# Transformer block mixing differential attention and RWKV-style recurrent heads, prompt plus decode

A Trainium2 kernel in Tile, and a series of changes to it. Each change is traced through the code, then its result is given.

The tokens are split into a first half of 544 columns (512 prompt tokens and 32 decode tokens) and a second half of 512, and 16 units, eight per half, each project one attention head and one pair of recurrent heads. `proj` runs TensorE over 16 contraction tiles with weights and activations split into high and low parts, summing three products in PSUM. Between matmuls, `pump` steps generator streams that do rotary embedding, scores, softmax, the recurrent chain and normalisation on TensorE, ScalarE, VectorE and GpSimd, sharing the PSUM banks `am`, `Y`, `sc` and `ch`. Waits on published names, `LAT` delays on an estimated clock and `drain` calls fix the program order. Within that order, tracked dependencies and the slots of each tag order the engines.

## The inputs

The reference program's inputs, by name, type and shape:

~~~text
x_prompt: float32 [1, 1024, 2048]
x_sample: float32 [1, 32, 2048]
cache_attn_k: float32 [1, 1, 256, 8, 2, 64]
cache_attn_v: float32 [1, 1, 256, 8, 128]
state_rwkv_wkv: float32 [1, 1, 16, 64, 64]
state_rwkv_shift: float32 [1, 1, 1, 3200]
norm_g: float32 [1, 2048]
w_in: float32 [1, 2048, 8320]
q_norm_g: float32 [1, 64]
k_norm_g: float32 [1, 64]
lambda_q1: float32 [1, 64]
lambda_k1: float32 [1, 64]
lambda_q2: float32 [1, 64]
lambda_k2: float32 [1, 64]
subln_g: float32 [1, 128]
shift_mu: float32 [1, 3200]
w0: float32 [1, 1024]
w_up: float32 [1, 64, 1024]
a0: float32 [1, 1024]
a_up: float32 [1, 64, 1024]
k_k: float32 [1, 1024]
k_a: float32 [1, 1024]
r_k: float32 [1, 16, 64]
lnx_g: float32 [1, 1024]
lnx_b: float32 [1, 1024]
w_out: float32 [1, 2048, 2048]
~~~

## The kernel

This version passes the check below. Parts that the changes do not touch are left out, as marked.

~~~python
import math
from contextlib import ExitStack
import numpy as np
import concourse.bacc as bacc
import concourse.bass as bass
import concourse.tile as tile
from concourse import mybir
from concourse.bass_utils import run_bass_kernel_spmd
F32 = mybir.dt.float32
F32R = mybir.dt.float32r
AF = mybir.ActivationFunctionType
ALU = mybir.AluOpType
AX = mybir.AxisListType
PSUM = bass.MemoryType.PSUM
DRAM = bass.MemoryType.DRAM
D = 2048
SEQ = 1024
DEC = 32
PAST = 256
KT = D // 128
NH = 8
NP = 8
L = 64
EPS = 1e-6
LNX_EPS = 64e-5
KAPPA = math.exp(-0.5)
LAM_INIT = 0.8 - 0.6 * math.exp(-0.3 * 0)
SCALE = 64 ** -0.5
NEG = -1e30
NA = 544
NB = 512
XORD_A = list(range(256)) + list(range(1024, 1056)) + list(range(256, 512))
LAT = dict(qkA=9500, qkB=2980, vA=5000, vB=9930, finA=4000, finB=4000, sc1A=1400, sc1B=2800, scAA=7000, scAB=3056, sc2A=3181, sc2B=4200, aTA=1500, aTB=2600, smp0A=3600, smp0B=3000, smp1A=9000, smp1B=7243, smp2A=1452, smp2B=1100, decA=3192, decB=6684, rnA=2646, rnB=3000, msA=8290, msB=8364, ms2A=2463, ms2B=1900, bk0A=3000, bk0B=3000, att0A=4044, att0B=1900, am2A=2100, am2B=265, Y2A=1950, Y2B=1950, boA=1350, boB=3075, ttA=25500, ttB=24000, t10A=1000, t10B=1000, c0A=1300, c0B=2447, c1A=2400, c1B=2200, c2A=1800, c2B=1800, c3A=1350, c3B=1500, postA=6000, post3A=8500, postB=4636, dmA=5550, dmB=4110, solveA=31509, solveB=33325, am=1200, Y=2208, scA=5863, sc1=2240, sc2=2872, x0A=1000, x0B=1000, bkA=2463, bkB=2000)
P3B = 3
C_ID, C_MASK, C_ST, C_END = 0, 128, 256, 288
P_NG, P_QG, P_KG, P_SUB, P_MU, P_W0, P_A0, P_KK, P_KA, P_RK, P_LG, P_LB, P_SH, P_END = (
    0, 16, 17, 18, 19, 44, 52, 60, 68, 76, 84, 92, 100, 125)
def build(tc, I, O):
    nc = tc.nc
    V, S, G, PE = nc.vector, nc.scalar, nc.gpsimd, nc.tensor
    ctx = ExitStack()
    sb = ctx.enter_context(tc.tile_pool(name="sb", bufs=1))
    ps = ctx.enter_context(tc.tile_pool(name="ps", bufs=1, space=PSUM))
    dr = ctx.enter_context(tc.tile_pool(name="dr", bufs=1, space=DRAM))
    cnt = [0]
    def T(shape, tag, dt=F32, bufs=1):
        cnt[0] += 1
        return sb.tile(shape, dt, tag=tag, name=f"{tag}_{cnt[0]}", bufs=bufs)
    def PT(tag, bufs, shape=(128, 512)):
        cnt[0] += 1
        return ps.tile(list(shape), F32, tag=tag, name=f"{tag}_{cnt[0]}", bufs=bufs)
    clk = [0.0]
    ready = {"am": 0.0, "Y": 0.0}
    held = {}
    def bank(tag, shape=(128, 512)):
        if tag not in held:
            held[tag] = PT(tag, 1, shape)
        return held[tag]
    def am():
        ready["am"] = None
        return bank("am")
    def ym():
        ready["Y"] = None
        return bank("Y")
    def scores2():
        return bank("sc", (128, 2, 512))
    mode = [(128, 128)]
    def shaped(k, m):
        now = tuple(next(z for z in (32, 64, 128) if x <= z) for x in (k, m))
        if now != mode[0]:
            clk[0] += 95.0
            mode[0] = now
    def mm(out, lhsT, rhs, start=True, stop=True, ways=1):
        n, m = 1, 1
        for d in rhs.shape[1:]:
            n *= d
        for d in lhsT.shape[1:]:
            m *= d
        shaped(lhsT.shape[0], m)
        load = 0.83 * m + 5.0
        clk[0] += (max(0.4375 * n + 6.0, load) if rhs.dtype == F32R else 2 * max(0.84 * n, load)) / ways
        PE.matmul(out, lhsT, rhs, start=start, stop=stop)
    def tr(out, in_, idn):
        shaped(*in_.shape)
        clk[0] += 110.0
        PE.transpose(out, in_, idn)
    def dmq(out, in_):
        if out.dtype == F32R:
            out, in_ = out.bitcast(F32), in_.bitcast(F32)
        nc.sync.dma_start(out, in_)
    class Stream:
        def __init__(self):
            self.q = []
            self.cur = None
            self.at = 0.0
            self.cond = None
            self.am = None
            self.done = set()
        def add(self, name, gen):
            self.q.append((name, gen))
        def due(self):
            if self.cur is None and not self.q or self.cond is not None and not self.cond():
                return None
            return max(self.at, *(ready[a] for a in self.am)) if self.am else self.at
        def run(self):
            c = clk[0]
            while clk[0] == c and self.step():
                pass
# ... lines 109 to 135 left out
    streams = (chs, dns, qks, pos, fis, ats, sms, los)
    def pump():
        for st in streams:
            st.run()
    def drain(st, name):
        while name not in st.done:
            if not st.step():
                pump()
                if not st.step() and name not in st.done:
                    nxt = [t for t in (x.due() for x in streams) if t is not None]
                    if not nxt:
                        raise RuntimeError("waits for what follows it: " + str(name))
                    clk[0] = max(clk[0], min(nxt))
                    pump()
    def dma(out, in_):
        if out.dtype == F32R:
            out, in_ = out.bitcast(F32), in_.bitcast(F32)
        nc.sync.dma_start(out, in_)
# ... lines 154 to 164 left out
    def col(base, i=0):
        return par[:, base + i:base + i + 1]
    rstd = T([128, 4], "rstd")
    def stats_b():
        for i in range(4, 8):
            ss = T([128, 2], "ss", bufs=2)
            for j in range(2):
                xt = T([128, 1024], f"E{j}")
                dma(xt, I["x_prompt"][i * 128:(i + 1) * 128, j * 1024:(j + 1) * 1024])
                S.activation(xt, xt, AF.Square, accum_out=ss[:, j:j + 1])
            V.tensor_tensor(rstd[:, i - 4:i - 3], ss[:, 0:1], ss[:, 1:2], op=ALU.add)
        S.activation(rstd, rstd, AF.Ln, bias=b_eps, scale=1.0 / D)
        S.activation(rstd, rstd, AF.Exp, scale=-0.5)
# ... lines 178 to 185 left out
    mixd = [dr.tile([16, 128, n], F32, name=f"mixd{i}") for i, n in enumerate((NA, NB))]
    kpast = dr.tile([NH, 128, 2, 512], F32R, name="kpast")
    Spast = dr.tile([NP, 128, 64], F32, name="Spast")
    vpast = dr.tile([NH, 128, 512], F32, name="vpast")
    XH = [None] * KT
    XL = [None] * KT
    def split_w(raw):
        wh = T([128, 4, 128], "wh", F32R, bufs=3)
        wl = T([128, 4, 128], "wl", F32R, bufs=3)
        S.copy(wh, raw)
        V.tensor_tensor(wl, raw, wh.bitcast(F32), op=ALU.subtract)
        return wh, wl
    def load_w(wsrc, g, q=nc.gpsimd):
        with tc.high_priority():
            raw = T([128, 4, 128], "wr", bufs=2)
            q.dma_start(raw, wsrc[:, g * 512:(g + 1) * 512].rearrange("p (k f) -> p k f", k=4))
            return split_w(raw)
    def load_w2(wsrc, g):
        with tc.high_priority():
            raw = T([128, 8, 128], "MM", bufs=2)
            nc.gpsimd.dma_start(raw, wsrc[:, g * 512:(g + 2) * 512].rearrange("p (k f) -> p k f", k=8))
            return {g + i: split_w(raw[:, 4 * i:4 * i + 4, :]) for i in range(2)}
    def split_x(k, src, g=None):
        n = src.shape[-1]
        XH[k] = T([128, n], f"xh{k}", F32R)
        XL[k] = T([128, n], f"xl{k}", F32R)
        if g is None:
            S.copy(XH[k], src)
            V.tensor_tensor(XL[k], src, XH[k].bitcast(F32), op=ALU.subtract)
        else:
            S.activation(XH[k], src, AF.Copy, scale=g)
            V.scalar_tensor_tensor(XL[k], src, g, XH[k].bitcast(F32), ALU.mult, ALU.subtract)
    rbs = [None]
    RAW = ["Ks", "Vt", "E0", "E1", "rsg", "AR", "BK", "ms", "UV", "rk", "ca", "MM", "AR", "P3", "v", "rsg"]
    BUFS = dict(AR=2, MM=2, rsg=2, t=4)
# ... lines 221 to 263 left out
    def rb_a():
        ones = T([128, 128], "p3", bufs=P3B)
        V.memset(ones, 1.0)
        rb = T([128, NA], "rb")
        for i, (c0, m) in enumerate(((0, 272), (272, 272))):
            p = (am, ym)[i]()
            mm(p[:, :m], ones, acc[:, c0:c0 + m])
            rsqrt(rb[:, c0:c0 + m], p[:, :m], 1.0 / D, b_eps)
        rbs[0] = rb
    def source(dram, scaled, tags=["t"] * KT, ahead=3):
        n = dram.shape[-1]
        tiles = []
        def load(k):
            if k < KT:
                xr = T([128, n], tags[k], bufs=BUFS.get(tags[k], 1))
                dma(xr, dram[:, k, :] if scaled else dram[k])
                tiles.append(xr)
        def split(k):
            if not k:
                for i in range(ahead):
                    load(i)
            split_x(k, tiles[k], col(P_NG, k) if scaled else None)
            load(k + ahead)
        return split
    def rb_b():
        n = NB
        ones = T([128, 128], "p3", bufs=P3B)
        V.memset(ones, 1.0)
        rb = T([128, n], "rb")
        for j in range(4):
            dg = T([128, 128], "p3", bufs=P3B)
            V.tensor_scalar(dg, ident, rstd[:, j:j + 1], None, ALU.mult)
            p = am()
            mm(p[:, :128], ones, dg)
            S.copy(rb[:, 128 * j:128 * j + 128], p[:, :128])
        rbs[0] = rb
    def normed(out, p, c0, n, blocks=None):
        r = rbs[0][:, c0:c0 + n]
        if blocks:
            p, r = (t.rearrange("p (a b) -> p a b", b=blocks) for t in (p, r))
        V.tensor_tensor(out, p, r, op=ALU.mult)
    def proj(wsrc, chunks, ws=None, nxt=None, pairs=False, banks=None):
        banks = banks or [PT("pj", 3) for _ in chunks]
        if len(chunks) == 2:
            order = [(0, 0), (0, 1), (1, 0), (1, 1), (0, 2), (0, 3), (1, 2), (1, 3)]
        else:
            order = [(0, g) for g in range(4)]
        ws = ws or {}
        for o, (b, g) in enumerate(order):
            if g not in ws:
                if pairs:
                    ws.update(load_w2(wsrc, g))
                else:
                    ws[g] = load_w(wsrc, g)
            wh, wl = ws[g]
            c0, n = chunks[b]
            for k in range(4 * g, 4 * g + 4):
                for m, (w, x) in enumerate(((wh, XH), (wh, XL), (wl, XH))):
                    mm(banks[b][:, :n], w[:, k % 4, :], x[k][:, c0:c0 + n],
                       start=(k == 0 and m == 0), stop=(k == KT - 1 and m == 2))
                if k < KT - 1:
                    if k % 4 == 3 or (k % 2 == 1 and n == 512):
                        pump()
                    else:
                        chs.run()
            if nxt and all(g != h for _, h in order[o + 1:]):
                for k in range(4 * g, 4 * g + 4):
                    nxt(k)
        return [(banks[b], c0, n) for b, (c0, n) in enumerate(chunks)]
    def rsqrt(t, src, scale, bias):
        S.activation(t, src, AF.Ln, bias=bias, scale=scale)
        S.activation(t, t, AF.Exp, scale=-0.5)
    def silu(out, banks):
        tmp = T(list(out.shape), "t", bufs=4)
        for (p, c0, n) in banks:
            normed(out[:, c0:c0 + n], p[:, :n], c0, n)
        S.activation(tmp, out, AF.Exp, scale=-1.0)
        S.activation(tmp, tmp, AF.Ln, bias=b_one)
        S.activation(tmp, tmp, AF.Exp, scale=-1.0)
        V.tensor_tensor(out, out, tmp, op=ALU.mult)
    def halves(n):
        return [(0, n)] if n <= 512 else [(0, n // 2), (n // 2, n - n // 2)]
    low, high = slice(0, 64), slice(64, 128)
    def split(hi, lo, src):
        S.copy(hi, src)
        V.tensor_tensor(lo, src, hi.bitcast(F32), op=ALU.subtract)
    def blocksum(out, hi, lo):
        mm(out, blkr, hi, stop=False)
        mm(out, blkr, lo, start=False)
    def lat(key, half):
        return LAT[key + "AB"[half]]
    def qk_start(which, banks, n):
        t1 = T([128, n], "t", bufs=4)
        t2 = T([128, n], "t", bufs=4)
        for (p, c0, m) in banks:
            normed(t1[:, c0:c0 + m], p[:, :m], c0, m)
        S.activation(t2, t1, AF.Square)
        th = T([128, n], "p3", F32R, bufs=P3B)
        tl = T([128, n], "p3", F32R, bufs=P3B)
        split(th, tl, t2)
        S.activation(t1, t1, AF.Copy, scale=col(P_QG if which == 0 else P_KG))
        t3 = T([128, n], "t", bufs=4)
        for q in range(4):
            dmq(t3[32 * q:32 * q + 32], t1[32 * (q ^ 1):32 * (q ^ 1) + 32])
        return t1, t2, t3, th, tl
    def passed(what, half, h):
        u = 8 * half + h
        return lambda: u == 0 or (what, u - 1) in ats.done
    def qk_task(which, half, h, tiles, st):
        n = (NA, NB)[half]
        t1, t2, t3, th, tl = tiles
        cosT, sinT = ropes[half]
        due = clk[0] + lat("qk", half)
        if which == 0:
            yield passed("scores", half, h)
        yield (max(0, due - clk[0]), "am") if half else (max(0, due - clk[0]), "am", "Y")
        for ((c0, m), bank_) in zip(halves(n), (am, ym)):
            pn = bank_()
            blocksum(pn[:, :m], th[:, c0:c0 + m], tl[:, c0:c0 + m])
            rsqrt(t2[:, c0:c0 + m], pn[:, :m], 1.0 / 64, b_eps)
        V.tensor_tensor(t1, t1, cosT, op=ALU.mult)
        V.tensor_tensor(t3, t3, sinT, op=ALU.mult)
        V.tensor_tensor(t1, t1, t3, op=ALU.add)
        V.tensor_tensor(t1, t1, t2, op=ALU.mult)
        if which == 0:
            Qd = T([128, 2, n], "Qd", F32R)
            Ql = Qlo[:, :, 0:n]
            for c, rows in enumerate((low, high)):
                S.copy(Qd[rows, c, :], t1[rows])
                V.tensor_tensor(Ql[rows, c, :], t1[rows], Qd[rows, c, :].bitcast(F32), op=ALU.subtract)
            dmq(Qd[high, 0, :], Qd[low, 0, :])
            dmq(Qd[low, 1, :], Qd[high, 1, :])
            st.update(Qd=Qd, Ql=Ql)
            if half == 0:
                qb = T([128, 64], "qb")
                G.memset(qb, 0.0)
                for c, rows in enumerate((low, high)):
                    G.tensor_copy(qb[rows, 32 * c:32 * c + 32], t1[rows, 256:288])
                st["qb"] = qb
            return
        Ks = T([128, 2, 1024], "Ks", F32R)
        k0 = 0 if half == 0 else 512
        kl = T([128, n], "t", F32R, bufs=4)
        for c, rows in enumerate((low, high)):
            S.copy(Ks[rows, c, k0:k0 + n], t1[rows])
            V.tensor_tensor(kl[rows], t1[rows], Ks[rows, c, k0:k0 + n].bitcast(F32), op=ALU.subtract)
        dmq(Ks[high, 0, k0:k0 + n], kl[low])
        dmq(Ks[low, 1, k0:k0 + n], kl[high])
        dma(O["kA" if half == 0 else "kB"][h], t1)
        if half == 0:
            ksm = T([128, 32], "kb")
            G.tensor_copy(ksm, t1[:, 256:288])
            st["ksm"] = ksm
            for c in range(2):
                dma(kpast[h][:, c, :].rearrange("p (a b) -> p a b", a=2),
                    Ks[:, c, 0:576].rearrange("p (a b) -> p a b", a=2)[:, :, 0:256])
        else:
            dma(Ks[:, :, 0:512], kpast[h])
        st["Ks"] = Ks
    def v_task(half, h, banks, st):
        n = (NA, NB)[half]
        vT = T([128, n], "t", bufs=4)
        for (p, c0, m) in banks:
            normed(vT[:, c0:c0 + m], p[:, :m], c0, m)
        dma(O["vA" if half == 0 else "vB"][h], vT)
        b0 = 0 if half == 0 else 4
        due = clk[0] + lat("v", half)
        yield passed("values", half, h)
        Vt = T([128, 8, 128], "Vt")
        if half == 1:
            dma(Vt[:, 0:4, :], vpast[h].rearrange("p (a b) -> p a b", a=4))
        yield (max(0, due - clk[0]), "am") if half else (max(0, due - clk[0]), "am", "Y")
        pt = am()
        for j in range(4):
            o = st["offs"][j]
            tr(pt[:, 128 * j:128 * j + 128], vT[:, o:o + 128], ident)
        S.copy(Vt[:, b0:b0 + 4, :], pt.rearrange("p (a b) -> p a b", a=4))
        if half == 0:
            pt = ym()
            tr(pt[0:32, 0:128], vT[:, 256:288], ident)
            S.copy(Vt[0:32, 4, :], pt[0:32, 0:128])
            dma(vpast[h].rearrange("p (a b) -> p a b", a=4), Vt[:, 0:4, :])
        st["Vt"] = Vt
    def att_finish(half, h, name, o_ps, m, il, st, c0):
        oj = T([128, 128], "os", bufs=2)
        S.activation(oj[:m], o_ps, AF.Copy, scale=il)
        sm = T([128, 2], "sm", bufs=4)
        os_ = T([128, 128], "os", bufs=2)
        S.activation(os_[:m], oj[:m], AF.Square, accum_out=sm[:m, 0:1])
        rsqrt(sm[:m, 1:2], sm[:m, 0:1], 1.0 / 128, b_eps[:m])
        S.activation(os_[:m], oj[:m], AF.Copy, scale=sm[:m, 1:2])
        def fin(born):
            yield lambda: "sg" in st
            yield max(0, born + lat("fin", half) - clk[0]), "am"
            pt = am()
            tr(pt[:, 0:m], os_[:m], ident[:m, :m])
            sg = st["sg"]
            V.scalar_tensor_tensor(sg[:, c0:c0 + m], pt[:, 0:m], subg, sg[:, c0:c0 + m],
                                   ALU.mult, ALU.mult)
        fis.add(("fin", half, h, name), fin(clk[0]))
    def sample_task(h, st):
        Et, qb, ksm, Vt = (st[a] for a in ("Et", "qb", "ksm", "Vt"))
        ck = Et[0][:, 512:768]
        dma(ck, I["ckT"][h])
        cv = Et[0][:, 768:1024].rearrange("p (j d) -> p j d", j=2)
        dma(cv, I["cv"][:, h, :].rearrange("(j p) d -> p j d", p=128))
        yield lat("smp0", 0), "am"
        p = am()
        mm(p[0:64, 0:256], qb, ck)
        mm(p[0:64, 256:288], qb, ksm)
        sx = T([64, 4], "sx")
        V.tensor_reduce(sx[:, 0:1], p[0:64, 0:288], AX.X, ALU.max)
        V.tensor_scalar(sx[:, 0:1], sx[:, 0:1], -SCALE, None, ALU.mult)
        es = Et[1][0:64, 512:800]
# ... lines 478 to 481 left out
        V.tensor_scalar(cmb, idst, sx[:, 2:3], lamcol, ALU.mult, ALU.mult)
        yield lat("smp1", 0), "am"
        p = am()
        for j in range(3):
# ... lines 486 to 489 left out
        V.tensor_copy(at[0:32, 2, :], p[0:32, 64:96])
        yield lat("smp2", 0), "am"
        po = am()
        for j in range(3):
            if j < 2:
                mm(po[0:32, :128], at[:, j, :], cv[:, j, :], start=(j == 0), stop=False)
            else:
                mm(po[0:32, :128], at[0:32, 2, :], Vt[0:32, 4, :], start=False)
        att_finish(0, h, 4, po[0:32, :128], 32, 1.0, st, 256)
    def att_task(half, h, st):
        yield lambda: "Vt" in st and "Ks" in st
        Qd, Ql, Ks, Vt, offs = (st[a] for a in ("Qd", "Ql", "Ks", "Vt", "offs"))
        def scores(out, c, qc, segs):
            for (d0, s0, m) in segs:
                mm(out[:, d0:d0 + m], Qd[:, c, qc:qc + 128], Ks[:, c, s0:s0 + m], stop=False)
                mm(out[:, d0:d0 + m], Ql[:, c, qc:qc + 128], Ks[:, c, s0:s0 + m], start=False)
        Et = st["Et"] = [T([128, 1024], "E0"), T([128, 1024], "E1")]
        if half == 0:
            sms.add(("smp", h), sample_task(h, st))
        yield lat("att0", half)
        for j in range(4):
            qt = j + 4 * half
# ... lines 512 to 517 left out
            E = Et
            mx = T([128, 2], "sm", bufs=4)
            l = T([128, 4], "l", bufs=2)
            if half == 0:
                sc = scores2()
                for c in range(2):
                    scores(sc[:, c, :], c, qc, segs)
                V.memset(sc[0:64, :, nk - 64:nk], NEG)
                V.tensor_reduce(mx, sc[:, :, :nk], AX.X, ALU.max)
                V.tensor_scalar(mx, mx, -SCALE, None, ALU.mult)
                for c in range(2):
                    S.activation(E[c][:, :nk], sc[:, c, :nk], AF.Exp, bias=mx[:, c:c + 1],
                                 scale=SCALE, accum_out=l[:, c:c + 1])
                dly = lat("scA", half) + 4.5 * nk
            else:
                for c in range(2):
                    if c:
                        yield lat("sc1", half) + 2 * nk
                    sc = scores2().rearrange("p a b -> p (a b)")
                    scores(sc, c, qc, segs)
                    V.memset(sc[0:64, nk - 64:nk], NEG)
                    V.tensor_reduce(mx[:, c:c + 1], sc[:, :nk], AX.X, ALU.max)
                    V.tensor_scalar(mx[:, c:c + 1], mx[:, c:c + 1], -SCALE, None, ALU.mult)
                    S.activation(E[c][:, :nk], sc[:, :nk], AF.Exp, bias=mx[:, c:c + 1],
                                 scale=SCALE, accum_out=l[:, c:c + 1])
                dly = lat("sc2", half) + 3.2 * nk
            if j == 3:
                ats.done.add(("scores", 8 * half + h))
            V.reciprocal(l[:, 2:4], l[:, 0:2])
            V.scalar_tensor_tensor(l[:, 1:2], l[:, 0:1], neglam, l[:, 3:4], ALU.mult, ALU.mult)
            V.scalar_tensor_tensor(E[0][:, :nk], E[1][:, :nk], l[:, 1:2], E[0][:, :nk],
                                   ALU.mult, ALU.add)
            nb = qt + 1
            yield dly
            aT = Et[1].rearrange("p (b t) -> p b t", t=128)
            pt = scores2().rearrange("p a (b t) -> p (a b) t", t=128)
            for kb in range(nb):
                tr(pt[:, kb, :], E[0][:, 128 * kb:128 * kb + 128], ident)
            S.copy(aT[:, 0:min(nb, 4), :], pt[:, 0:min(nb, 4), :])
            if nb > 4:
                S.copy(aT[:, 4:nb, :], pt[:, 4:nb, :])
            yield lat("aT", half), "am"
            po = am()
            for kb in range(nb):
                mm(po[:, :128], aT[:, kb, :], Vt[:, kb, :], start=(kb == 0), stop=(kb == nb - 1))
            att_finish(half, h, j, po[:, :128], 128, l[:, 2:3], st, qc)
        if half == 0:
            yield lambda: ("smp", h) in sms.done
        ats.done.add(("values", 8 * half + h))
        yield lambda: all(("fin", half, h, j) in fis.done for j in range(5 - half))
        dma(mixd[half][h], st["sg"])
    def stats_task():
        stats_b()
        yield 0
    def shift_tile(half, ncnk, banks, j, dst):
        p3 = T([128, ncnk, 65], "p3", bufs=P3B)
        if half == 0:
            (pa, _, _), (pb, _, _) = banks
            normed(p3[:, 0:4, 1:65], pa[:, 0:256], 0, 256, 64)
            normed(p3[:, 8, 1:33], pa[:, 256:288], 256, 32)
            normed(p3[:, 4:8, 1:65], pb[:, 0:256], 288, 256, 64)
            G.memset(p3[:, 8, 33:65], 0.0)
            G.tensor_copy(p3[:, 8, 0:1], par[:, P_SH + j:P_SH + j + 1])
            G.tensor_copy(shout[:, 1, j:j + 1], p3[:, 8, 32:33])
        else:
            normed(p3[:, :, 1:65], banks[0][0], 0, 512, 64)
        G.tensor_copy(p3[:, 1:8, 0], p3[:, 0:7, 64])
        G.tensor_copy(p3[:, 0, 0:1], prevs[:, j:j + 1])
        if half == 0:
            G.tensor_copy(prevs[:, j:j + 1], p3[:, 7, 64:65])
        else:
            G.tensor_copy(shout[:, 0, j:j + 1], p3[:, 7, 64:65])
        V.tensor_tensor(dst, p3[:, :, 0:64], p3[:, :, 1:65], op=ALU.subtract)
        V.scalar_tensor_tensor(dst, dst, col(P_MU, j), p3[:, :, 1:65], ALU.mult, ALU.add)
    CHUNKS = ([(0, 288), (288, 256)], [(0, 512)])
    def lora(half, ws=None):
        ncnk = (9, 8)[half]
        spare = scores2()
        banks = proj(I["w_in"][56], CHUNKS[half], ws, banks=None if half else [spare[:, 0, :], spare[:, 1, :]])
        Lt = T([128, ncnk, 64], "p3", bufs=P3B)
        shift_tile(half, ncnk, banks, 24, Lt)
        S.activation(Lt[0:64], Lt[0:64], AF.Tanh)
        tc.keep_in_program_order(S.preload_act_table_set("natural_log_exp_and_others"))
        W = ncnk * 64
# ... lines 602 to 610 left out
        return Ls
    def flat(t):
        return t.rearrange("p c t -> p (c t)")
    def rw_decay(half, i, st, Lt):
        ncnk = (9, 8)[half]
        W = ncnk * 64
# ... lines 617 to 627 left out
        for (c0, m) in halves(W):
            for w in range(2):
                if c0 or w:
                    yield lat("Y2", half), "Y"
                p = ym()
                mm(p[:, :m], wuh[:, w, :], Lt[:, w, c0:c0 + m], stop=False)
                mm(p[:, :m], wul[:, w, :], Lt[:, w, c0:c0 + m], start=False)
                S.activation(flat(ca[:, w])[:, c0:c0 + m], p[:, :m], AF.Exp, scale=-1.0,
                             bias=neg[:, 8 * w + i:8 * w + i + 1])
        ca2 = ca.rearrange("p w c t -> p (w c t)")
# ... lines 638 to 640 left out
        if half == 0:
            G.memset(c_[:, 8, 32:64], 0.0)
        for c in range(ncnk):
            V.tensor_tensor_scan(c_[:, c], ones[:, 0:64], c_[:, c], 0.0, ALU.mult, ALU.add)
        P3 = T([128, ncnk, 65], "P3")
        G.memset(P3[:, :, 0:1], 1.0)
        S.activation(P3[:, :, 1:65], c_, AF.Exp, scale=-KAPPA)
        S.activation(c_, c_, AF.Exp, scale=KAPPA)
        PL = T([128, 2, ncnk], "PL", bufs=2)
        V.tensor_copy(PL[:, 0], P3[:, :, 64])
        V.tensor_copy(PL[low, 1], P3[high, :, 64])
        st.update(ca=ca, P3=P3, PL=PL)
    SUBS = ([(0, 4), (4, 9)], [(0, 4), (4, 8)])
    def after(sub, stream, kind, back):
        j = sub - back
        return lambda: j < 0 or (kind, j // 2, j % 2) in stream.done
    solved = [0.0]
    def rw_down(half, i, sub, st):
        lo, hi = SUBS[half][sub]
        cn = hi - lo
        W = cn * 64
        ng = 2 * cn
        gsub = 2 * (8 * half + i) + sub
        yield lambda: "rk" in st and "PL" in st
        c_, a = st["ca"][:, 0, lo:hi], st["ca"][:, 1, lo:hi]
        P3 = st["P3"][:, lo:hi]
        r, k = st["rk"][:, 0, lo:hi], st["rk"][:, 1, lo:hi]
        BK = T([128, cn, 2, 64], "BK")
        rn = BK.rearrange("p c a t -> p (c a t)")[:, 0:W]
        S.activation(rn, k.rearrange("p c t -> p (c t)"), AF.Square, scale=col(P_KK, i))
        rh = T([128, W], "p3", F32R, bufs=P3B)
        rl = T([128, W], "kk", F32R)
        split(rh, rl, rn)
        yield lat("rn", half), "Y"
        p = ym()
        blocksum(p[:, :W], rh, rl)
        V.tensor_scalar(rn, p[:, :W], 1e-24, None, ALU.max)
        rsqrt(rn, rn, 1.0, 0.0)
        rn = rn.rearrange("p (c t) -> p c t", t=64)
        kk = T([128, cn, 64], "kk")
        V.scalar_tensor_tensor(kk, k, col(P_KK, i), rn, ALU.mult, ALU.mult)
        yield after(gsub, chs, "chain", 2)
        AR = T([128, cn, 2, 64], "AR", bufs=2)
        V.scalar_tensor_tensor(AR[:, :, 0, :], kk, -1.0, P3[:, :, 0:64], ALU.mult, ALU.mult)
        V.tensor_tensor(kk, kk, a, op=ALU.mult)
        V.tensor_tensor(AR[:, :, 1, :], r, P3[:, :, 1:65], op=ALU.mult)
        S.activation(a, a, AF.Identity, scale=col(P_KA, i), bias=nka[:, i:i + 1])
        V.scalar_tensor_tensor(k, a, 1.0, k, ALU.add, ALU.mult)
        V.tensor_tensor(BK[:, :, 1, :], k, c_, op=ALU.mult)
        V.tensor_tensor(BK[:, :, 0, :], kk, c_, op=ALU.mult)
        MM = T([128, cn, 2, 192], "MM", bufs=2)
        key = "ms"
        for c0 in range(0, cn, 4):
            m = min(4, cn - c0)
            yield lat(key, half), "Y", "am"
            key = "ms2"
            ps2 = (ym(), am())
# ... lines 698 to 708 left out
        dm = dr.tile([2, ng, 32, 32], F32, name=f"dm{half}_{i}_{sub}", tag="dm", bufs=2)
# ... lines 710 to 725 left out
        dt = dr.tile([2, ng, R * nq, 32], F32, name=f"dt{half}_{i}_{sub}", tag="dt", bufs=2)
        dtv = dt.rearrange("b g (q w) t -> w (b g) q t", w=R)
        for w in range(R):
            dma(dtv[w], ts_[w * nb:(w + 1) * nb])
        solved[0] = max(clk[0] + lat("dm", half), solved[0]) + lat("solve", half)
        t_m = solved[0]
        for c0 in range(0, cn, 4):
            m = min(4, cn - c0)
            yield lat("bk", half), "Y"
            p = ym()
            for j in range(m):
                tr(p[:, 128 * j:128 * j + 128], BK[:, c0 + j].rearrange("p a t -> p (a t)"), ident)
            for h in range(2):
                S.copy(MM[:, c0:c0 + m, h, 64:128],
                       p[:, :128 * m].rearrange("p (a b) -> p a b", b=128)[:, :, 64 * h:64 * h + 64])
        yield after(gsub, pos, "post", 2)
        bo = T([128, cn, 64], "bo", bufs=2)
        V.scalar_tensor_tensor(bo, r, col(P_RK, i), k, ALU.mult, ALU.mult)
        bh = T([128, W], "p3", F32R, bufs=P3B)
        bl = T([128, W], "kk", F32R)
        split(bh, bl, flat(bo))
        yield lambda: "v" in st
        yield lat("bo", half), "Y"
        p = ym()
        blocksum(p[:, :W], bh, bl)
        V.tensor_tensor(flat(bo), p[:, :W], flat(st["v"][:, lo:hi]), op=ALU.mult)
        st[sub] = dict(AR=AR, MM=MM, MMg=MMg, dt=dt, bo=bo, t_m=t_m)
    def rw_chain(half, i, sub, st):
        lo, hi = SUBS[half][sub]
        cn = hi - lo
        ng = 2 * cn
        gsub = 2 * (8 * half + i) + sub
        AR, MM, MMg, dt, t_m = (st[sub][n] for n in ("AR", "MM", "MMg", "dt", "t_m"))
        PL, v = st["PL"], st["v"]
        UV = T([128, cn, 2, 64], "UV")
        UVf = UV.rearrange("p c h t -> p c (h t)")
        yield lat("bk0", half)
        p = bank("ch")
        for j in range(2):
            tr(p[:, 128 * j:128 * j + 128], flat(v)[:, 64 * lo + 128 * j:64 * lo + 128 * j + 128], ident)
        if cn == 5:
            tr(p[0:64, 256:384], v[:, 8, :], ident)
# ... lines 768 to 772 left out
        if sub == 1:
            chs.done.add(("vread", 8 * half + i))
        TT = TTb[:, 0:cn]
        dtg = dt.rearrange("b (c h) s t -> b h s c t", h=2)
# ... lines 777 to 780 left out
        J = (cn + 1) // 2
# ... lines 782 to 789 left out
        def whole(f, out, in_):
            f(out[:, 0:2, :].rearrange("p j t -> p (j t)"), in_[:, 0:64])
            if cn == 5:
                f(out[0:64, 2, :], in_[0:64, 64:96])
# ... lines 794 to 817 left out
        Y = T([128, 3, 128], "Yt")
# ... lines 819 to 827 left out
        for c in order:
            gc = lo + c
            if c == 4:
                S_ = T([128, 2, 64], "S0")
# ... lines 832 to 834 left out
            else:
                S_ = st["Sw"]
# ... lines 837 to 841 left out
            RS = T([128, 128], "RS")
# ... lines 843 to 846 left out
            SP = T([64, 2, 64], "SP")
# ... lines 848 to 852 left out
            V.tensor_copy(UV[low, c, 1, :], ch[high, 128:192])
            yield lat("c3", half)
            for h in range(2):
                mm(ch[:, 192 + 64 * h:256 + 64 * h], MM[:, c, h, 64:192], UV[:, c, h, :])
            for h, hr in enumerate((low, high)):
                V.scalar_tensor_tensor(S_[hr, h, :], ch[low, 192 + 64 * h:256 + 64 * h], PL[low, h, gc:gc + 1],
                                       SP[:, h, :], ALU.mult, ALU.add)
            if c == 4:
# ... lines 861 to 871 left out
    def rw_post(half, i, sub, st):
        yield lambda: sub in st and "Y" in st[sub]
        Y, bo = st[sub]["Y"], st[sub]["bo"]
        ngr = 3 if (half, sub) == (0, 1) else 2
        nn = 2 * ngr
        Yv = Y[:, 0:ngr].rearrange("p g (h t) -> p (g h) t", h=2)
        gs = T([128, 2, 6], "gs")
        V.tensor_reduce(gs[:, 0, :nn], Yv, AX.X, ALU.add)
        V.tensor_scalar(gs[:, 0, :nn], gs[:, 0, :nn], -1.0 / 64, None, ALU.mult)
        V.tensor_tensor(Yv, Yv, gs[:, 0, :nn].unsqueeze(2).to_broadcast([128, nn, 64]), op=ALU.add)
        sq = T([128, nn, 64], "p3", bufs=P3B)
        S.activation(sq, Yv, AF.Square)
        V.tensor_reduce(gs[:, 1, :nn], sq, AX.X, ALU.add)
        rsqrt(gs[:, 1, :nn], gs[:, 1, :nn], 1.0 / 64, b_lnx)
        V.tensor_tensor(Yv, Yv, gs[:, 1, :nn].unsqueeze(2).to_broadcast([128, nn, 64]), op=ALU.mult)
        yield lambda: "sg" in st
        yield lat("post" if ngr == 2 else "post3", half), "am"
        sg = st["sg"]
        p = am()
        for g in range(2):
            tr(p[:, 128 * g:128 * g + 128], Y[:, g, :], ident)
        if ngr == 3:
            tr(p[:, 256:320], Y[0:64, 2, :], ident[0:64, 0:64])
        bof = flat(bo)
        m = 256 if ngr == 2 else 288
        V.scalar_tensor_tensor(bof[:, 0:m], p[:, 0:m], col(P_LG, i), bof[:, 0:m], ALU.mult, ALU.add)
        if half == 1 or sub == 0:
            parts = [(256 * sub, 0, 256)]
        else:
            parts = [(256, 256, 32), (288, 0, 256)]
        for (x0, b0, m) in parts:
            V.scalar_tensor_tensor(sg[:, x0:x0 + m], bof[:, b0:b0 + m], col(P_LB, i), sg[:, x0:x0 + m],
                                   ALU.add, ALU.mult)
        if sub == 1:
            dma(mixd[half][8 + i], sg)
    def chain_when_down(half, i, sub, st):
        yield lambda: sub in st
        yield from rw_chain(half, i, sub, st)
    def out_proj(half, f, nxt=None):
        n = (NA, NB)[half]
        xr = T([128, n], "t", bufs=4)
        dma(xr, I["xA" if half == 0 else "xB"][:, f, :])
        for (p, c0, m) in proj(I["w_out"][f], CHUNKS[half], nxt=nxt, pairs=half == 1):
            V.tensor_tensor(xr[:, c0:c0 + m], p[:, :m], xr[:, c0:c0 + m], op=ALU.add)
        dma(O["yA" if half == 0 else "yB"][f], xr)
    ropes = [None, None]
    def load_rope(half):
        n = (NA, NB)[half]
        cs = T([128, n], "cos")
        sn = T([128, n], "sin")
        dma(cs, I["cosA" if half == 0 else "cosB"])
        dma(sn, I["sinA" if half == 0 else "sinB"])
        ropes[half] = (cs, sn)
    rb_a()
    ready["am"] = clk[0]
    load_rope(0)
    Lt = lora(0, wpre)
    srs = []
    for u in range(16):
        half, i = divmod(u, 8)
        n, ncnk, chunks = (NA, NB)[half], (9, 8)[half], CHUNKS[half]
        if u == 8:
            rb_b()
            ready["am"] = clk[0]
            load_rope(1)
            drain(los, ("decay", 7))
            Lt = lora(1)
        sa = dict(offs=[0, 128, 288, 416] if half == 0 else [0, 128, 256, 384])
        sr = dict()
        srs.append(sr)
        los.add(("decay", u), rw_decay(half, i, sr, Lt))
        for sub in range(2):
            dns.add(("down", u, sub), rw_down(half, i, sub, sr))
            chs.add(("chain", u, sub), chain_when_down(half, i, sub, sr))
            pos.add(("post", u, sub), rw_post(half, i, sub, sr))
        def q_stage():
            banks = proj(I["w_in"][i], chunks)
            qks.add(("q", u), qk_task(0, half, i, qk_start(0, banks, n), sa))
        def k_stage(prev):
            banks = proj(I["w_in"][8 + i], chunks)
            drain(qks, (prev, u))
            qks.add(("k", u), qk_task(1, half, i, qk_start(1, banks, n), sa))
        def v_stage(prev):
            banks = proj(I["w_in"][16 + i], chunks)
            drain(qks, (prev, u))
            qks.add(("v", u), v_task(half, i, banks, sa))
        def ga_stage():
            banks = proj(I["w_in"][24 + i], chunks)
            if u:
                drain(ats, ("att", u - 1))
            sg = T([128, n], "asg")
            silu(sg, banks)
            sa["sg"] = sg
        def rw_stage(t):
            banks = proj(I["w_in"][32 + 8 * t + i], chunks)
            if t == 0:
                if u:
                    drain(dns, ("down", u - 1, 1))
                sr["rk_"] = T([128, 2, ncnk, 64], "rk")
            rk = sr["rk_"]
            if t < 2:
                shift_tile(half, ncnk, banks, 8 * t + i, rk[:, t])
                if t == 1:
                    if half == 0:
                        G.memset(rk[:, 1, 8, 32:64], 0.0)
                    sr["rk"] = rk
                return
            if u:
                drain(chs, ("vread", u - 1))
            v = T([128, ncnk, 64], "v")
            shift_tile(half, ncnk, banks, 16 + i, v)
            sr["v"] = v
        def gr_stage():
            banks = proj(I["w_in"][57 + i], chunks,
                         nxt={7: source(I["xB"], True), 15: source(mixd[0], False)}.get(u))
            if u > 1:
                drain(pos, ("post", u - 2, 1))
            sg = T([128, n], "rsg", bufs=2)
            silu(sg, banks)
            sr["sg"] = sg
        att_stages = [(q_stage,), (v_stage, "q"), (k_stage, "v")] if half == 0 else [
            (q_stage,), (k_stage, "q"), (v_stage, "k")]
        for stage, *args in att_stages:
            stage(*args)
            pump()
        ats.add(("att", u), att_task(half, i, sa))
        if u == 5:
            ats.add("stats", stats_task())
        ga_stage()
        drain(qks, ("k" if half == 0 else "v", u))
        pump()
        for t in range(3):
            rw_stage(t)
            pump()
        gr_stage()
        pump()
    for f in range(KT):
        if f == KT - 1:
            drain(ats, ("att", 15))
            drain(pos, ("post", 15, 1))
        out_proj(0, f, source(mixd[1], False, RAW, KT) if f == KT - 1 else None)
    for f in range(KT):
        out_proj(1, f)
    dma(O["shift"], shout)
    ctx.close()
def _tables(pos):
    inv = (np.float32(10000.0) ** (-np.arange(32, dtype=np.float32) / np.float32(32))).astype(np.float32)
    ang = pos.astype(np.float32)[None, :] * inv[:, None]
    c, s = np.cos(ang).astype(np.float32), np.sin(ang).astype(np.float32)
    return (np.ascontiguousarray(np.concatenate([c, c, c, c], 0)),
            np.ascontiguousarray(np.concatenate([-s, s, -s, s], 0)))
def _tinit(nb, ways, nq):
    t = np.zeros((ways, nb, nq, 32), np.float32)
    for w in range(ways):
        for q in range(nq):
            if q * ways + w < 32:
                t[w, :, q, q * ways + w] = 1.0
    return t.reshape(ways * nb, nq * 32)
def _consts():
    c = np.zeros((128, C_END + 128), np.float32)
    p = np.arange(128)
    c[:, C_ID:C_ID + 128] = np.eye(128)
    c[:, C_END:C_END + 128] = (p[:, None] // 64) == (p[None, :] // 64)
    t = np.arange(64)
    c[:, C_MASK:C_MASK + 64] = t[None, :] > (p % 64)[:, None]
    c[:, C_MASK + 64:C_MASK + 128] = t[None, :] >= (p % 64)[:, None]
    c[:64, C_ST:C_ST + 32] = (p[:64, None] % 32) == np.arange(32)[None, :]
    return c
def _layout(x):
# ... lines 1041 to 1054 left out
    def cols(v):
        return v.reshape(-1, 128).T
    g2 = lambda v: np.tile(v.reshape(64, 1), (2, 1))
# ... lines 1058 to 1070 left out
_OUT = {"yA": (16, 128, NA), "yB": (16, 128, NB), "kA": (NH, 128, NA), "kB": (NH, 128, NB),
        "vA": (NH, 128, NA), "vB": (NH, 128, NB), "wkvp": (NP, 128, 64), "wkvs": (NP, 128, 64),
        "shift": (128, 2, 25)}
def kernel(**inputs):
    arrays = _layout(inputs)
    nc = bacc.Bacc("TRN2", target_bir_lowering=False, num_devices=1)
    I = {k: nc.dram_tensor(k, v.shape, mybir.dt.from_np(v.dtype), kind="ExternalInput").ap()
         for k, v in arrays.items()}
    O = {k: nc.dram_tensor(k, s, F32, kind="ExternalOutput").ap() for k, s in _OUT.items()}
# ... lines 1080 to 1082 left out
    def tokens(nm):
        A, B = np.asarray(r[nm + "A"]), np.asarray(r[nm + "B"])
        m = A.shape[0]
        A = A.reshape(m * 128, NA).T
        B = B.reshape(m * 128, NB).T
        out = np.empty((SEQ + DEC, m * 128), np.float32)
        out[XORD_A] = A
        out[512:1024] = B
        return out[:SEQ], out[SEQ:]
# ... lines 1092 to 1101 left out
~~~

## The check

Each version is built for the chip and then run in the instruction-level simulator with its race detector on. The run must end, and the outputs must be finite and agree with the reference within bounds. A version can fail by a data race (a PSUM bank conflict among them), a semaphore race, a deadlock, NaN or inf, wrong values, a read of memory that it has not written, or a refusal by the build. The simulator fills memory that was never written with NaN and refuses most reads of bytes that still belong to an earlier tile. Tile gives a tile its slot at its first write; tiles of one tag take their slots in the order in which the code first writes them, while other ready work may be reordered; a deadlock over slots is found when the kernel is built.

## Change 1, to the kernel above

~~~diff
--- before.py
+++ after.py
@@ -30,7 +30,7 @@
 NA = 544
 NB = 512
 XORD_A = list(range(256)) + list(range(1024, 1056)) + list(range(256, 512))
-LAT = dict(qkA=9500, qkB=2980, vA=5000, vB=9930, finA=4000, finB=4000, sc1A=1400, sc1B=2800, scAA=7000, scAB=3056, sc2A=3181, sc2B=4200, aTA=1500, aTB=2600, smp0A=3600, smp0B=3000, smp1A=9000, smp1B=7243, smp2A=1452, smp2B=1100, decA=3192, decB=6684, rnA=2646, rnB=3000, msA=8290, msB=8364, ms2A=2463, ms2B=1900, bk0A=3000, bk0B=3000, att0A=4044, att0B=1900, am2A=2100, am2B=265, Y2A=1950, Y2B=1950, boA=1350, boB=3075, ttA=25500, ttB=24000, t10A=1000, t10B=1000, c0A=1300, c0B=2447, c1A=2400, c1B=2200, c2A=1800, c2B=1800, c3A=1350, c3B=1500, postA=6000, post3A=8500, postB=4636, dmA=5550, dmB=4110, solveA=31509, solveB=33325, am=1200, Y=2208, scA=5863, sc1=2240, sc2=2872, x0A=1000, x0B=1000, bkA=2463, bkB=2000)
+LAT = dict(qkA=9500, qkB=2980, vA=9930, vB=9930, finA=4000, finB=4000, sc1A=1400, sc1B=2800, scAA=7000, scAB=3056, sc2A=3181, sc2B=4200, aTA=1500, aTB=2600, smp0A=3600, smp0B=3000, smp1A=9000, smp1B=7243, smp2A=1452, smp2B=1100, decA=3192, decB=6684, rnA=2646, rnB=3000, msA=8290, msB=8364, ms2A=2463, ms2B=1900, bk0A=3000, bk0B=3000, att0A=4044, att0B=1900, am2A=2100, am2B=265, Y2A=1950, Y2B=1950, boA=1350, boB=3075, ttA=25500, ttB=24000, t10A=1000, t10B=1000, c0A=1300, c0B=2447, c1A=2400, c1B=2200, c2A=1800, c2B=1800, c3A=1350, c3B=1500, postA=6000, post3A=8500, postB=4636, dmA=5550, dmB=4110, solveA=31509, solveB=33325, am=1200, Y=2208, scA=5863, sc1=2240, sc2=2872, x0A=1000, x0B=1000, bkA=2463, bkB=2000)
 P3B = 3
 C_ID, C_MASK, C_ST, C_END = 0, 128, 256, 288
 P_NG, P_QG, P_KG, P_SUB, P_MU, P_W0, P_A0, P_KK, P_KA, P_RK, P_LG, P_LB, P_SH, P_END = (
@@ -661,10 +661,10 @@
         W = cn * 64
         ng = 2 * cn
         gsub = 2 * (8 * half + i) + sub
-        yield lambda: "rk" in st and "PL" in st
+        yield lambda: "v" in st and "PL" in st
         c_, a = st["ca"][:, 0, lo:hi], st["ca"][:, 1, lo:hi]
         P3 = st["P3"][:, lo:hi]
-        r, k = st["rk"][:, 0, lo:hi], st["rk"][:, 1, lo:hi]
+        r, k, v = st["rk"][:, 0, lo:hi], st["rk"][:, 1, lo:hi], st["v"][:, lo:hi]
         BK = T([128, cn, 2, 64], "BK")
         rn = BK.rearrange("p c a t -> p (c a t)")[:, 0:W]
         S.activation(rn, k.rearrange("p c t -> p (c t)"), AF.Square, scale=col(P_KK, i))
@@ -744,11 +744,10 @@
         bh = T([128, W], "p3", F32R, bufs=P3B)
         bl = T([128, W], "kk", F32R)
         split(bh, bl, flat(bo))
-        yield lambda: "v" in st
         yield lat("bo", half), "Y"
         p = ym()
         blocksum(p[:, :W], bh, bl)
-        V.tensor_tensor(flat(bo), p[:, :W], flat(st["v"][:, lo:hi]), op=ALU.mult)
+        V.tensor_tensor(flat(bo), p[:, :W], flat(v), op=ALU.mult)
         st[sub] = dict(AR=AR, MM=MM, MMg=MMg, dt=dt, bo=bo, t_m=t_m)
     def rw_chain(half, i, sub, st):
         lo, hi = SUBS[half][sub]
@@ -971,16 +970,14 @@
             rk = sr["rk_"]
             if t < 2:
                 shift_tile(half, ncnk, banks, 8 * t + i, rk[:, t])
-                if t == 1:
-                    if half == 0:
-                        G.memset(rk[:, 1, 8, 32:64], 0.0)
-                    sr["rk"] = rk
                 return
             if u:
                 drain(chs, ("vread", u - 1))
             v = T([128, ncnk, 64], "v")
             shift_tile(half, ncnk, banks, 16 + i, v)
-            sr["v"] = v
+            if half == 0:
+                G.memset(rk[:, 1, 8, 32:64], 0.0)
+            sr.update(rk=rk, v=v)
         def gr_stage():
             banks = proj(I["w_in"][57 + i], chunks,
                          nxt={7: source(I["xB"], True), 15: source(mixd[0], False)}.get(u))
~~~

The change lengthens the half 0 latency of `v_task`, publishes `rk` and `v` together at the end of the V stage, and makes `rw_down` wait for `v` at its start. Two things are to be checked: whether the memset of `rk[:, 1, 8, 32:64]` precedes every use of that block by `rw_down`, and whether every `drain` on `dns` or `chs` can finish with `v` published at that point.

In `rw_stage` the line `G.memset(rk[:, 1, 8, 32:64], 0.0)` now stands after `shift_tile(half, ncnk, banks, 16 + i, v)` and directly before `sr.update(rk=rk, v=v)`. `rw_down` opens with `yield lambda: "v" in st and "PL" in st`, on that same dictionary. Block 8 lies in `SUBS[0][1]`, which is (4, 9), and its first use is the `AF.Square` activation over `k`, below that yield. The memset is earlier in program order, so the tracked dependency makes ScalarE wait for it.

`drain(dns, ("down", u - 1, 1))` runs at `t == 0` of unit u, while `v` of unit u-1 was published at `t == 2` of unit u-1. The chain and post that this down awaits, two places back, belong to unit u-2, whose `gr_stage` has published `sg`. `drain(chs, ("vread", u - 1))` comes after that drain, so `chain_when_down` finds both parts of unit u-1. The single `v` slot is rewritten only after both drains, when the product with `flat(v)` has already been issued.

Verdict: it passes the check.

Result: the version passed the check.

## Change 2, on top of change 1

~~~diff
--- before.py
+++ after.py
@@ -497,7 +497,7 @@
                 mm(po[0:32, :128], at[0:32, 2, :], Vt[0:32, 4, :], start=False)
         att_finish(0, h, 4, po[0:32, :128], 32, 1.0, st, 256)
     def att_task(half, h, st):
-        yield lambda: "Vt" in st and "Ks" in st
+        yield lambda: "Vt" in st
         Qd, Ql, Ks, Vt, offs = (st[a] for a in ("Qd", "Ql", "Ks", "Vt", "offs"))
         def scores(out, c, qc, segs):
             for (d0, s0, m) in segs:
@@ -662,6 +662,8 @@
         ng = 2 * cn
         gsub = 2 * (8 * half + i) + sub
         yield lambda: "v" in st and "PL" in st
+        yield after(gsub, chs, "chain", 2)
+        yield after(gsub, pos, "post", 2)
         c_, a = st["ca"][:, 0, lo:hi], st["ca"][:, 1, lo:hi]
         P3 = st["P3"][:, lo:hi]
         r, k, v = st["rk"][:, 0, lo:hi], st["rk"][:, 1, lo:hi], st["v"][:, lo:hi]
@@ -679,7 +681,6 @@
         rn = rn.rearrange("p (c t) -> p c t", t=64)
         kk = T([128, cn, 64], "kk")
         V.scalar_tensor_tensor(kk, k, col(P_KK, i), rn, ALU.mult, ALU.mult)
-        yield after(gsub, chs, "chain", 2)
         AR = T([128, cn, 2, 64], "AR", bufs=2)
         V.scalar_tensor_tensor(AR[:, :, 0, :], kk, -1.0, P3[:, :, 0:64], ALU.mult, ALU.mult)
         V.tensor_tensor(kk, kk, a, op=ALU.mult)
@@ -738,7 +739,6 @@
             for h in range(2):
                 S.copy(MM[:, c0:c0 + m, h, 64:128],
                        p[:, :128 * m].rearrange("p (a b) -> p a b", b=128)[:, :, 64 * h:64 * h + 64])
-        yield after(gsub, pos, "post", 2)
         bo = T([128, cn, 64], "bo", bufs=2)
         V.scalar_tensor_tensor(bo, r, col(P_RK, i), k, ALU.mult, ALU.mult)
         bh = T([128, W], "p3", F32R, bufs=P3B)
@@ -946,14 +946,17 @@
         def q_stage():
             banks = proj(I["w_in"][i], chunks)
             qks.add(("q", u), qk_task(0, half, i, qk_start(0, banks, n), sa))
-        def k_stage(prev):
+        def k_stage():
             banks = proj(I["w_in"][8 + i], chunks)
-            drain(qks, (prev, u))
+            drain(qks, ("q", u))
             qks.add(("k", u), qk_task(1, half, i, qk_start(1, banks, n), sa))
-        def v_stage(prev):
+        def v_stage():
             banks = proj(I["w_in"][16 + i], chunks)
-            drain(qks, (prev, u))
+            drain(qks, ("k", u))
             qks.add(("v", u), v_task(half, i, banks, sa))
+            ats.add(("att", u), att_task(half, i, sa))
+            if u == 5:
+                ats.add("stats", stats_task())
         def ga_stage():
             banks = proj(I["w_in"][24 + i], chunks)
             if u:
@@ -962,46 +965,42 @@
             silu(sg, banks)
             sa["sg"] = sg
         def rw_stage(t):
-            banks = proj(I["w_in"][32 + 8 * t + i], chunks)
-            if t == 0:
+            def run():
+                banks = proj(I["w_in"][32 + 8 * t + i], chunks,
+                             nxt={(7, 2): source(I["xB"], True), (15, 2): source(mixd[0], False)}.get((u, t)))
+                if t == 0:
+                    if u:
+                        drain(dns, ("down", u - 1, 1))
+                    sr["rk_"] = T([128, 2, ncnk, 64], "rk")
+                rk = sr["rk_"]
+                if t < 2:
+                    shift_tile(half, ncnk, banks, 8 * t + i, rk[:, t])
+                    return
                 if u:
-                    drain(dns, ("down", u - 1, 1))
-                sr["rk_"] = T([128, 2, ncnk, 64], "rk")
-            rk = sr["rk_"]
-            if t < 2:
-                shift_tile(half, ncnk, banks, 8 * t + i, rk[:, t])
-                return
-            if u:
-                drain(chs, ("vread", u - 1))
-            v = T([128, ncnk, 64], "v")
-            shift_tile(half, ncnk, banks, 16 + i, v)
-            if half == 0:
-                G.memset(rk[:, 1, 8, 32:64], 0.0)
-            sr.update(rk=rk, v=v)
+                    drain(chs, ("vread", u - 1))
+                v = T([128, ncnk, 64], "v")
+                shift_tile(half, ncnk, banks, 16 + i, v)
+                if half == 0:
+                    G.memset(rk[:, 1, 8, 32:64], 0.0)
+                sr.update(rk=rk, v=v)
+            return run
         def gr_stage():
-            banks = proj(I["w_in"][57 + i], chunks,
-                         nxt={7: source(I["xB"], True), 15: source(mixd[0], False)}.get(u))
+            banks = proj(I["w_in"][57 + i], chunks)
             if u > 1:
                 drain(pos, ("post", u - 2, 1))
             sg = T([128, n], "rsg", bufs=2)
             silu(sg, banks)
             sr["sg"] = sg
-        att_stages = [(q_stage,), (v_stage, "q"), (k_stage, "v")] if half == 0 else [
-            (q_stage,), (k_stage, "q"), (v_stage, "k")]
-        for stage, *args in att_stages:
-            stage(*args)
+        r_stage, kr_stage, vr_stage = map(rw_stage, range(3))
+        if half == 0:
+            stages = (q_stage, gr_stage, k_stage, ga_stage, v_stage, r_stage, kr_stage, vr_stage)
+        else:
+            stages = (q_stage, k_stage, v_stage, ga_stage, gr_stage, r_stage, kr_stage, vr_stage)
+        for stage in stages:
+            stage()
             pump()
-        ats.add(("att", u), att_task(half, i, sa))
-        if u == 5:
-            ats.add("stats", stats_task())
-        ga_stage()
-        drain(qks, ("k" if half == 0 else "v", u))
-        pump()
-        for t in range(3):
-            rw_stage(t)
-            pump()
-        gr_stage()
-        pump()
+            if half == 1 and stage is ga_stage or half == 0 and stage is r_stage:
+                drain(qks, ("v", u))
     for f in range(KT):
         if f == KT - 1:
             drain(ats, ("att", 15))
~~~

The change moves the chain and post waits to the start of `rw_down`, reorders the stages, queues K before V in both halves, and loads the next `source` in `vr_stage`. Two things are to be checked: whether `Ks` is set whenever `att_task` finds `Vt`, and whether every post that `rw_down` awaits can finish on an `sg` that `gr_stage` has already published.

The K form of `qk_task` ends on `st["Ks"] = Ks`, and `v_task` ends on `st["Vt"] = Vt`. `v_stage` calls `drain(qks, ("k", u))` before it queues the V task, in both halves, and `k_stage` drains `("q", u)` first. A set `Vt` therefore implies `Ks`, `Qd` and `Ql`. The one `Ks` slot is safe too: Q waits for `passed("scores", half, h)`, a mark set at `j == 3`, after the last `scores` call of unit u-1.

`after(gsub, pos, "post", 2)` names the post of unit u-1 with the same `sub`. That post needs the `sg` of unit u-1. `gr_stage` is second in the half 0 tuple and fifth in the half 1 tuple, and `vr_stage` is last in both. `rw_down` passes its first wait only when `vr_stage` of unit u publishes `v`, so `sg` of unit u-1 is already there.

The post of unit u-2 that `gr_stage` drains rests on a down that `r_stage` of unit u-1 drained. No wait points forward. The `source` in `vr_stage` follows every other projection of its half.

Verdict: it passes the check.

Result: the version passed the check.

## Change 3, on top of change 2

~~~diff
--- before.py
+++ after.py
@@ -366,17 +366,11 @@
         for q in range(4):
             dmq(t3[32 * q:32 * q + 32], t1[32 * (q ^ 1):32 * (q ^ 1) + 32])
         return t1, t2, t3, th, tl
-    def passed(what, half, h):
-        u = 8 * half + h
-        return lambda: u == 0 or (what, u - 1) in ats.done
     def qk_task(which, half, h, tiles, st):
         n = (NA, NB)[half]
         t1, t2, t3, th, tl = tiles
         cosT, sinT = ropes[half]
-        due = clk[0] + lat("qk", half)
-        if which == 0:
-            yield passed("scores", half, h)
-        yield (max(0, due - clk[0]), "am") if half else (max(0, due - clk[0]), "am", "Y")
+        yield (lat("qk", half), "am") if half else (lat("qk", half), "am", "Y")
         for ((c0, m), bank_) in zip(halves(n), (am, ym)):
             pn = bank_()
             blocksum(pn[:, :m], th[:, c0:c0 + m], tl[:, c0:c0 + m])
@@ -422,17 +416,15 @@
         st["Ks"] = Ks
     def v_task(half, h, banks, st):
         n = (NA, NB)[half]
+        Vt = T([128, 8, 128], "Vt")
+        if half == 1:
+            dma(Vt[:, 0:4, :], vpast[h].rearrange("p (a b) -> p a b", a=4))
         vT = T([128, n], "t", bufs=4)
         for (p, c0, m) in banks:
             normed(vT[:, c0:c0 + m], p[:, :m], c0, m)
         dma(O["vA" if half == 0 else "vB"][h], vT)
         b0 = 0 if half == 0 else 4
-        due = clk[0] + lat("v", half)
-        yield passed("values", half, h)
-        Vt = T([128, 8, 128], "Vt")
-        if half == 1:
-            dma(Vt[:, 0:4, :], vpast[h].rearrange("p (a b) -> p a b", a=4))
-        yield (max(0, due - clk[0]), "am") if half else (max(0, due - clk[0]), "am", "Y")
+        yield (lat("v", half), "am") if half else (lat("v", half), "am", "Y")
         pt = am()
         for j in range(4):
             o = st["offs"][j]
@@ -541,8 +533,6 @@
                     S.activation(E[c][:, :nk], sc[:, :nk], AF.Exp, bias=mx[:, c:c + 1],
                                  scale=SCALE, accum_out=l[:, c:c + 1])
                 dly = lat("sc2", half) + 3.2 * nk
-            if j == 3:
-                ats.done.add(("scores", 8 * half + h))
             V.reciprocal(l[:, 2:4], l[:, 0:2])
             V.scalar_tensor_tensor(l[:, 1:2], l[:, 0:1], neglam, l[:, 3:4], ALU.mult, ALU.mult)
             V.scalar_tensor_tensor(E[0][:, :nk], E[1][:, :nk], l[:, 1:2], E[0][:, :nk],
@@ -563,7 +553,6 @@
             att_finish(half, h, j, po[:, :128], 128, l[:, 2:3], st, qc)
         if half == 0:
             yield lambda: ("smp", h) in sms.done
-        ats.done.add(("values", 8 * half + h))
         yield lambda: all(("fin", half, h, j) in fis.done for j in range(5 - half))
         dma(mixd[half][h], st["sg"])
     def stats_task():
@@ -945,6 +934,8 @@
             pos.add(("post", u, sub), rw_post(half, i, sub, sr))
         def q_stage():
             banks = proj(I["w_in"][i], chunks)
+            if u:
+                drain(ats, ("att", u - 1))
             qks.add(("q", u), qk_task(0, half, i, qk_start(0, banks, n), sa))
         def k_stage():
             banks = proj(I["w_in"][8 + i], chunks)
@@ -959,15 +950,12 @@
                 ats.add("stats", stats_task())
         def ga_stage():
             banks = proj(I["w_in"][24 + i], chunks)
-            if u:
-                drain(ats, ("att", u - 1))
             sg = T([128, n], "asg")
             silu(sg, banks)
             sa["sg"] = sg
         def rw_stage(t):
             def run():
-                banks = proj(I["w_in"][32 + 8 * t + i], chunks,
-                             nxt={(7, 2): source(I["xB"], True), (15, 2): source(mixd[0], False)}.get((u, t)))
+                banks = proj(I["w_in"][32 + 8 * t + i], chunks)
                 if t == 0:
                     if u:
                         drain(dns, ("down", u - 1, 1))
@@ -985,7 +973,8 @@
                 sr.update(rk=rk, v=v)
             return run
         def gr_stage():
-            banks = proj(I["w_in"][57 + i], chunks)
+            banks = proj(I["w_in"][57 + i], chunks,
+                         nxt={7: source(I["xB"], True), 15: source(mixd[0], False)}.get(u))
             if u > 1:
                 drain(pos, ("post", u - 2, 1))
             sg = T([128, n], "rsg", bufs=2)
@@ -993,13 +982,13 @@
             sr["sg"] = sg
         r_stage, kr_stage, vr_stage = map(rw_stage, range(3))
         if half == 0:
-            stages = (q_stage, gr_stage, k_stage, ga_stage, v_stage, r_stage, kr_stage, vr_stage)
+            stages = (q_stage, ga_stage, k_stage, r_stage, v_stage, kr_stage, vr_stage, gr_stage)
         else:
-            stages = (q_stage, k_stage, v_stage, ga_stage, gr_stage, r_stage, kr_stage, vr_stage)
+            stages = (q_stage, k_stage, v_stage, ga_stage, r_stage, kr_stage, vr_stage, gr_stage)
         for stage in stages:
             stage()
             pump()
-            if half == 1 and stage is ga_stage or half == 0 and stage is r_stage:
+            if half == 1 and stage is ga_stage or half == 0 and stage is kr_stage:
                 drain(qks, ("v", u))
     for f in range(KT):
         if f == KT - 1:
~~~

The change replaces the `passed` waits by one drain of the previous attention in `q_stage`, reorders the stages, and returns the `source` loads to `gr_stage`. Two things are to be checked: whether all reads of `Qd`, `Qlo` and `Vt` by one unit are issued before the next unit writes them, and whether `r_stage` gets a `p3` slot without a cycle while K holds `th` and `tl`.

`q_stage` now runs `drain(ats, ("att", u - 1))` before `qk_start` and before it queues the Q task. `scores` reads `Qd` and `Ql` inside `att_task`; the `po` matmuls read `Vt`, as does `sample_task` in half 0. `att_task` of half 0 yields on `("smp", h) in sms.done` before it ends. The Q task and the later `v_task` therefore write after those reads. The drain can end, because unit u-1 has drained its V task and `ga_stage` has published its `sg`.

`p3` has `P3B = 3` slots. In half 0 `r_stage` follows `k_stage`, so `th` and `tl` hold two until K's `blocksum`. `rw_down` keeps `rh` or `bh` across a yield, but `r_stage` drains `("down", u - 1, 1)` before `shift_tile`, and the downs of unit u still wait for `v`. The third slot is thus freed by work traced earlier. Every reader of the new tile stands inside `shift_tile` and touches neither `am` nor `Y`, so K's `blocksum` does not depend on it.

`gr_stage` is last, so its `source` replaces `XH` after the other projections.

Verdict: it passes the check.

Result: the version passed the check.

## Change 4, on top of change 2

~~~diff
--- before.py
+++ after.py
@@ -966,8 +966,7 @@
             sa["sg"] = sg
         def rw_stage(t):
             def run():
-                banks = proj(I["w_in"][32 + 8 * t + i], chunks,
-                             nxt={(7, 2): source(I["xB"], True), (15, 2): source(mixd[0], False)}.get((u, t)))
+                banks = proj(I["w_in"][32 + 8 * t + i], chunks)
                 if t == 0:
                     if u:
                         drain(dns, ("down", u - 1, 1))
@@ -985,7 +984,7 @@
                 sr.update(rk=rk, v=v)
             return run
         def gr_stage():
-            banks = proj(I["w_in"][57 + i], chunks)
+            banks = proj(I["w_in"][57 + i], chunks, nxt=source(mixd[0], False) if u == 15 else None)
             if u > 1:
                 drain(pos, ("post", u - 2, 1))
             sg = T([128, n], "rsg", bufs=2)
@@ -993,9 +992,9 @@
             sr["sg"] = sg
         r_stage, kr_stage, vr_stage = map(rw_stage, range(3))
         if half == 0:
-            stages = (q_stage, gr_stage, k_stage, ga_stage, v_stage, r_stage, kr_stage, vr_stage)
+            stages = (q_stage, ga_stage, k_stage, gr_stage, v_stage, r_stage, kr_stage, vr_stage)
         else:
-            stages = (q_stage, k_stage, v_stage, ga_stage, gr_stage, r_stage, kr_stage, vr_stage)
+            stages = (q_stage, k_stage, v_stage, ga_stage, r_stage, kr_stage, vr_stage, gr_stage)
         for stage in stages:
             stage()
             pump()
~~~

The change swaps `ga_stage` and `gr_stage` in half 0, moves `gr_stage` to the end in half 1, and edits which projections carry a `source` as `nxt`. Two things are to be checked: whether the `t` slots held by a pending `qk_task` leave one for `tmp` in `silu`, and whether `XH` and `XL` hold the split of `xB` when `lora(1)` and the half 1 projections read them.

Tag `t` has 4 slots. A pending `qk_task` holds `t1`, `t2` and `t3`, and `ga_stage` or `gr_stage` of half 0 meets one such task at a time, since `k_stage` drains Q and `v_stage` drains K. `tmp` takes the fourth slot, its readers all stand inside `silu`, and `kl` is written and read within one step of K, before or after `silu`. In half 1 only `vT` is pending beside `ga_stage`. This place holds.

`XH[k]` and `XL[k]` are rebound in `split_x`, which a `source` closure calls through `nxt`. The diff deletes the entry `(7, 2): source(I["xB"], True)`, and the new `gr_stage` passes `source(mixd[0], False) if u == 15 else None`, so unit 7 gets `None`. At `u == 8`, `lora(1)` and then the projections of half 1 read the tiles of the first half. These are 544 columns wide, so the chunk `(0, 512)` stays in range, and every byte read is written and finite.

`rb_b` scales those products with `rstd` of rows 512 to 1023. Keys, values, recurrent states and `mixd[1]` of the second half come from the wrong tokens, while the decode tokens, which belong to the first half, stay right.

Verdict: it gives wrong values.

Result: the version gave wrong values.

~~~text
output 0 (1, 1024, 2048): relative error 4.891e-01 (under 2e-2 is asked for); farthest at (0, 795, 1723): 2.5198771953582764 for -1.5778496265411377
output 1 (1, 32, 2048): relative error 4.299e-06 (under 2e-2 is asked for); farthest at (0, 4, 332): 0.1434105634689331 for 0.1434319019317627
output 2 (1, 1, 1024, 8, 2, 64): relative error 1.001e+00 (under 2e-2 is asked for); farthest at (0, 0, 786, 3, 0, 31): -3.412008285522461 for 2.952746629714966
output 3 (1, 1, 1024, 8, 128): relative error 1.000e+00 (under 2e-2 is asked for); farthest at (0, 0, 954, 6, 57): 3.862177610397339 for -2.8412747383117676
output 4 (1, 1, 16, 64, 64): relative error 1.390e+00 (under 2e-2 is asked for); farthest at (0, 0, 13, 28, 16): -2.907205581665039 for 2.7147016525268555
[cut]
~~~
